# A change to a kernel

A Trainium2 kernel in raw Bass. Each change is traced through the code before it is run; then its result is given, and at the end why.

## The inputs

From the reference program:

~~~python
D_MODEL = 1024
BATCH = 1
SEQ = 256
DEPTH = 2
N_META = 16
N_MIXERS = 2
N_A_LAYERS = (DEPTH + 1) // 2
N_B_LAYERS = DEPTH // 2
DA_HEADS = 8
DA_HEAD_DIM = D_MODEL // (2 * DA_HEADS)
DA_V_DIM = 2 * DA_HEAD_DIM
Q_BLOCK = 128
SUBLN_EPS = 1e-5
RW_HEAD_DIM = 64
RW_HEADS = D_MODEL // RW_HEAD_DIM
RW_DECAY_LORA = 64
RW_AAA_LORA = 64
RW_GATE_LORA = 160
RW_N_MIX = 6
RW_LNX_EPS = 64e-5
D_FF = 2816
N_EXPERTS = 8
TOP_K = 2
D_FF_EXPERT = 3584
LN_EPS = 1e-5
DEEPNORM_ALPHA = (2.0 * DEPTH) ** 0.25
DEEPNORM_BETA = (8.0 * DEPTH) ** -0.25
N_EVEN = (DEPTH + 1) // 2
N_ODD = DEPTH // 2
MLA_HEADS = 8
MLA_Q_RANK = 384
MLA_KV_RANK = 256
MLA_NOPE = 64
MLA_ROPE = 32
MLA_V = 64
MLA_QK = MLA_NOPE + MLA_ROPE
RET_HEADS = 8
RET_DK = 64
RET_DV = 64
RET_CHUNK = 128
RET_DECAY_BASE = 5.0
GLA_HEADS = 4
GLA_DK = 128
GLA_DV = 256
GLA_GATE_RANK = 16
GLA_TAU = 16.0
GLA_CHUNK = 64
CONV_W = 3
ROPE_THETA = 10000.0
EPS = 1e-6
EVEN_OUT = MLA_HEADS * MLA_V + RET_HEADS * RET_DV
def setup_inputs(seed=0):
    out = dict(first_inputs(seed))
    for name, value in second_inputs(seed + 1).items():
        if name != "x":
            out[name + "_2"] = value
    return out
def setup_inputs(seed=0):
    import zlib
    import numpy as np
    out = dict(_drawn_inputs(seed))
    spreads = {}
    factors = {'attn_lam_k2': 5.596,
     'attn_subln_g': 2.674,
     'rw_k_k': 3.286,
     'rw_lnx_g': 3.473,
     'rw_lnx_b': 3.015,
     'mla_q_norm_2': 8.0,
     'mla_kv_norm_2': 8.0,
     'mla_q_head_norm_2': 8.0,
     'mla_k_head_norm_2': 8.0,
     'ret_out_norm_2': 18.808,
     'mix_norm_odd_2': 2.926,
     'gla_b_gate_fwd_2': 3.871,
     'gla_b_gate_bwd_2': 3.927,
     'gla_out_norm_2': 19.209,
     'ffn_conv_b_2': 13.97,
     'ffn_norm_2': 8.0}
    for name, (base, spread) in spreads.items():
        noise = np.random.default_rng([zlib.crc32(name.encode()), seed]).standard_normal(out[name].shape)
        drawn = base * np.exp(spread * noise) if base else spread * noise
        out[name] = __import__('jax').numpy.asarray(drawn.astype(out[name].dtype))
    for name, factor in factors.items():
        out[name] = (out[name] * factor).astype(out[name].dtype)
    return out
~~~

## The kernel

This version passes the check below. Parts that the changes do not touch are left out, as marked.

~~~python
import numpy as np
import concourse.bass as bass
from concourse import mybir
from contextlib import ExitStack, nullcontext
D, T0, T1, C = 1024, 272, 256, 56
FF, FE, NE = 2816, 3584, 8
ALPHA = float(4.0 ** 0.25)
LAM_INIT = 0.8 - 0.6 * float(np.exp(0.0))
BW = 3072
RING = 3
SLOTS = 2
PIECE = 1024
# ... lines 13 to 45 left out
    t += tiles_of("e_c", w, 8, cuts(640, 128))
    t += tiles_of("e_t", w, 8, E_T)
    t += tiles_of("e_g", w, 8, cuts(512, 128, 2208))
    t += tiles_of("uq", g("mla_w_uq_2", 0), 3, [(0, 384), (384, 384)])
    t += tiles_of("ukv", g("mla_w_ukv_2", 0), 2, [(0, 512), (512, 512)])
# ... lines 51 to 135 left out
    at, out = 0, {}
# ... lines 137 to 141 left out
    at, n = columns(items)
# ... lines 143 to 216 left out
        self.sem, self.n, self.at = sem, 0, {}
    def on(self, *key):
        self.n += 1
        if key:
            assert self.at.setdefault(key, self.n) == self.n, key
        return self.sem, 1
    def mark(self, *key):
        assert self.at.setdefault(key, self.n) == self.n, key
    def now(self):
        return self.sem, self.n
# ... lines 227 to 232 left out
    def wait_ge(self, *events):
        for sem, v in events:
            if v > self.past.get(id(sem), 0):
                self.eng.wait_ge(sem, v)
                self.past[id(sem)] = v
# ... lines 238 to 253 left out
        self.at, self.gone = {}, {}
# ... lines 255 to 264 left out
        self.at[key] = b
# ... lines 266 to 271 left out
    high, low, slot, before = {}, {}, {}, {}
    at = {"next": 0, "piece": 0, "low": None, "ahead": True}
# ... lines 274 to 321 left out
def build(nc, x_d, ws_d, par_d, con_d, dis_d, scn_d, rel_d, ow_d, moe_d, pos_d, out_d):
    fp32, i32, u32, f32r = mybir.dt.float32, mybir.dt.int32, mybir.dt.uint32, mybir.dt.float32r
    ALU, ACT, AX = mybir.AluOpType, mybir.ActivationFunctionType, mybir.AxisListType
    MUL, ADD, SUB, MAXO, MINO = ALU.mult, ALU.add, ALU.subtract, ALU.max, ALU.min
    ctx = ExitStack()
    with ctx:
# ... lines 328 to 334 left out
        par_t, con_t, pos_t = sb("par", [128, np_]), sb("con", [128, nc_]), sb("pos", [128, 8], i32)
        flag_t = sb("flag", [128, 8], i32)[:, 0:1]
        xt = sb("xt", [128, 8 * T0])
        AB = 8 * T0
        XW = AB + 112
        NL = 2 * SLOTS * BW + 4 * XW
# ... lines 341 to 346 left out
        scan_t = sb("scan_t", [128, NL])
# ... lines 348 to 357 left out
        arena = sb("arena", [128, NA])
        ps_t = ctx.enter_context(nc.psum_tensor("ps", [128, 8, 512], fp32))
        PS = ps_t[:, :, :]
        def par(n):
            return par_t[:, pc[n][0]:pc[n][0] + pc[n][1]]
        def con(n):
            return con_t[:, cc[n][0]:cc[n][0] + cc[n][1]]
        def cut(t, off, *shape):
            n = int(np.prod(shape))
            assert off + n <= t.shape[1], (off, shape, t.shape)
            v = t[:, off:off + n]
            if len(shape) == 2:
                v = v.rearrange("p (a b) -> p a b", a=shape[0])
            if len(shape) == 3:
                v = v.rearrange("p (a b c) -> p a b c", a=shape[0], b=shape[1])
            return v
        def at(off, *shape):
            return cut(arena, off, *shape)
        def bc(v, *shape):
            return v.broadcast_to([v.shape[0], *shape])
        def f32(v):
            return v.bitcast(fp32)
        pe, dv, ac, po = (Signal(sem(f"s_{n}_done")) for n in ("pe", "dve", "act", "pool"))
# ... lines 381 to 394 left out
        tiles = {}
# ... lines 396 to 404 left out
        def split_high(w, e, turn, *free, pieces=range(3)):
            for bi, p in high_at.get(turn, ()):
                if p not in pieces:
                    continue
                c = piece_of(bi, p)
                w.wait_ge(loaded(bi), *slot_free(bi), *free)
                e.activation(sh[slot_of[bi]][:, c], ring[:, bi % RING, c], ACT.Copy).then_inc(*ac.on("high", bi, p))
        def split_low(w, e, turn, *free, pieces=range(3)):
            for bi, p in low_at.get(turn, ()):
                if p in pieces:
                    c, s = piece_of(bi, p), slot_of[bi]
                    w.wait_ge(ac["high", bi, p], *slot_free(bi), *free)
                    e.tensor_tensor(sl[s][:, c], ring[:, bi % RING, c], f32(sh[s][:, c]), SUB).then_inc(*dv.on("low", bi, p))
# ... lines 418 to 576 left out
        X = cut(xt, 0, 8, T0)
# ... lines 578 to 606 left out
        def attention_pe(w, e):
# ... lines 608 to 641 left out
            def sums(i, hs):
# ... lines 643 to 666 left out
        def attention_dve(w, e):
            e.memset(PS, 0.0).then_inc(*dv.on("cleared"))
            for s in range(2):
                for v in (xh, xl):
                    e.memset(f32(v[s][:, AB:XW]), 0.0).then_inc(*dv.on())
# ... lines 672 to 692 left out
            for i in (1, 2):
                w.wait_ge(dv.now())
                e.tensor_tensor(lam_pr, par(f"lam_q{i}"), par(f"lam_k{i}"), MUL).then_inc(*dv.on())
                w.wait_ge(dv.now())
                e.tensor_reduce(lam[:, i - 1:i], lam_pr, AX.X, ADD).then_inc(*dv.on("lam dots", i))
# ... lines 698 to 702 left out
            e.tensor_scalar(lam[:, 6:7], par("subln"), 1.0 - LAM_INIT, None, MUL).then_inc(*dv.on())
            def soften(u):
                b, m = psum["scores", u], a_sm[u % NB]
                w.wait_ge(pe["scores", u], dv.now())
                e.tensor_reduce(m[:, 2:4], PS[:, b:b + 2, 0:T0], AX.X, MINO).then_inc(*dv.on("negmax", u))
# ... lines 708 to 746 left out
        def attention_act(w, e):
# ... lines 748 to 770 left out
            e.activation(lam[:, 2:4], lam[:, 0:2], ACT.Exp).then_inc(*ac.on("lam exp"))
# ... lines 772 to 779 left out
            def exps(u):
                b, i = psum["scores", u], u % NB
                E, m = a_ex[i], a_sm[i]
                w.wait_ge(dv["negmax", u], *([dv["weighed", u - NB]] if u >= NB else []))
# ... lines 784 to 788 left out
            def values(h):
                w.wait_ge(pe["values", h])
                e.activation(Oa[:, h, :], PS[:, psum["values", h], 0:T0], ACT.Copy).then_inc(*ac.on("values", h))
                e.activation(Qa[:, h, :], PS[:, psum["values", h], 0:T0], ACT.Square).then_inc(*ac.on("sub squares", h))
# ... lines 793 to 848 left out
        def ffn_dve(w, e):
            w.wait_ge(IN_PAR)
            e.tensor_scalar(own_share, par("mu00"), -1.0, 1.0, MUL, ADD).then_inc(*dv.on())
            w.wait_ge(dv.now())
            e.tensor_tensor(own_share, own_share, par("mu10"), SUB).then_inc(*dv.on("own share"))
# ... lines 854 to 932 left out
        def mix_dve(w, e, m, k, v, *free):
            w.wait_ge(dv["differences"], IN_PAR, *free)
            e.scalar_tensor_tensor(out=v, in0=DP[:, k, :], scalar=par(f"mu0{m}")[:, k:k + 1], in1=X[:, k, :], op0=MUL, op1=ADD).then_inc(*dv.on())
            w.wait_ge(dv.now())
            e.scalar_tensor_tensor(out=v, in0=DN[:, k, :], scalar=par(f"mu1{m}")[:, k:k + 1], in1=v, op0=MUL, op1=ADD).then_inc(*dv.on("mixed", m, k))
# ... lines 938 to 952 left out
        def mix_part(w, e, m, k):
            w.wait_ge(dv["mixed", m, k], pe["after", mix_free[m]])
# ... lines 955 to 961 left out
        def project_dve(w, e):
# ... lines 963 to 980 left out
            for n, i in enumerate(tiles["rkv2"]):
                w.wait_ge(ac["rkv1", n])
                e.tensor_scalar(KK[:, n, :], Kr[:, n, :], par("k_k")[:, n:n + 1], None, MUL).then_inc(*dv.on("kk", n))
# ... lines 984 to 996 left out
        def project_act(w, e):
            first_mix_act(w, e, 8)
            w.wait_ge(*bar("ffn"))
            for m, dst in enumerate((Rr, Kr, Vr)):
                for n, i in enumerate(tiles[f"rkv{m}"]):
# ... lines 1002 to 1004 left out
                    else:
                        w.wait_ge(dv["kk", n], *([pe["kk sum", n - 2]] if n > 1 else []))
                        e.activation(XS[:, n % 2, :], KK[:, n, :], ACT.Square).then_inc(*ac.on("kk square", n))
# ... lines 1008 to 1029 left out
        def project_pool(w, e):
            w.wait_ge(*bar("ffn"))
            w.wait_ge(pe["after", "rkv2"])
# ... lines 1033 to 1258 left out
        def scan_act(w, e):
            w.wait_ge(IN_SCN, IN_PAR)
            def steps(n):
                d = dirs[n]
                for hf in range(2):
                    d0 = slice(4 * hf, 4 * hf + 4)
                    t1, t2, cum = d.t1[hf], d.t2[hf], d.AR[:, 0, d0, :]
                    for name, dst, bias in (("w2", t1, f"w0{n}"), ("a2", t2, f"a0{n}")):
                        for i in range(4):
                            w.wait_ge(pe[name, n, hf, i])
                            e.activation(dst[:, i, :], PS[:, psum[name, n, hf, i], 0:T0], ACT.Sigmoid, bias=par(bias)[:, 4 * hf + i:4 * hf + i + 1]).then_inc(
                                *ac.on("sigmoid", name, n, hf, i))
                            psum.gone[name, n, hf, i] = [ac.now()]
                        if name == "a2":
                            w.wait_ge(ac.now(), dv["k_a rest"])
                            for i in range(4):
                                k = 4 * hf + i
                                e.activation(d.BK[:, 1, k, :], t2[:, i, :], ACT.Identity, scale=par("k_a")[:, k:k + 1], bias=ka_rest[:, k:k + 1]).then_inc(*ac.on())
# ... lines 1277 to 1279 left out
                    e.activation(d.AR[:, 1, d0, :], cum, ACT.Exp, scale=lam_w).then_inc(*ac.on("decay", n, hf))
                    w.wait_ge(dv["keys", n, hf])
                    e.activation(t2, cum, ACT.Exp, scale=-lam_w).then_inc(*ac.on("inverse decay", n, hf))
                    w.wait_ge(dv["shifted", n, hf])
                    e.activation(t1, t1, ACT.Exp, scale=lam_w).then_inc(*ac.on("decay before", n, hf))
# ... lines 1285 to 1328 left out
            def bonus():
                for k in range(8):
                    for n, v in ((0, VV[:, k, :]), (1, va1)):
                        w.wait_ge(pe["out a", n, k], dv["prepared", 1, 1], *([dv["out b", k - 1]] if n and k else []))
                        e.activation(v, PS[:, psum["out a", n, k], 0:T0], ACT.Sigmoid, bias=par(f"a0{n}")[:, k:k + 1]).then_inc(*ac.on("out a", n, k))
# ... lines 1334 to 1337 left out
                    e.activation(VV[:, k, :], VV[:, k, :], ACT.Identity, scale=par("k_a")[:, k:k + 1], bias=ka_rest2[:, k:k + 1]).then_inc(*ac.on("key of out", k))
# ... lines 1339 to 1350 left out
        def scan_dve(w, e):
            w.wait_ge(*bar("project"), IN_SCN, IN_PAR)
            for i, v in enumerate((ka_rest, ka_rest2)):
                e.tensor_scalar(v, par("k_a"), -1.0 - i, 1.0 + i, MUL, ADD).then_inc(*dv.on())
# ... lines 1355 to 1437 left out
                            e.tensor_tensor(d.S, d.S, decay, MUL).then_inc(*dv.on("S", *u))
                        else:
                            e.tensor_tensor(pairs(d.S), eights(b), pairs(decay), MUL).then_inc(*dv.on("S", *u))
# ... lines 1441 to 1454 left out
            def bonus():
                for k in range(8):
# ... lines 1457 to 1466 left out
                    e.scalar_tensor_tensor(out=va, in0=va, scalar=par("r_k")[:, k:k + 1], in1=Rr[:, k, :], op0=MUL, op1=MUL).then_inc(*dv.on("quad", k))
# ... lines 1468 to 1472 left out
                for k in range(8):
                    yield
                    w.wait_ge(ac["rwkv gate", k])
                    e.scalar_tensor_tensor(out=VV[:, k, :], in0=VV[:, k, :], scalar=par("lnx_b")[:, k:k + 1], in1=gate[:, k, :], op0=ADD, op1=MUL).then_inc(*dv.on())
# ... lines 1477 to 1486 left out
        def out_pe(w, e):
# ... lines 1488 to 1498 left out
            for k in range(8):
                b, free = psum.take(("y scale", k))
                w.wait_ge(*free, dv["y scales"], po["heads out"])
# ... lines 1502 to 1505 left out
        def out_act(w, e):
            w.wait_ge(*bar("scan"))
            for k in range(8):
                w.wait_ge(pe["centred", k])
                e.activation(SQ[:, k, :], PS[:, psum["centred", k], 0:T0], ACT.Square).then_inc(*ac.on("y square", k))
            split_high(w, e, "rwkv out")
            w.wait_ge(pe["y var"], IN_CON)
            e.activation(rs[0:16, :], PS[0:16, psum["y var",], 0:T0], ACT.Sqrt, bias=con("eps")[0:16, 2:3]).then_inc(*ac.on("y root"))
# ... lines 1514 to 1549 left out
        def out_pool(w, e):
            w.wait_ge(*bar("scan"))
            w.wait_ge(IN_CON)
            e.tensor_copy(heads_out[0:16], bc(con("ident")[0:16, 0:16, None], 16, 64)).then_inc(*po.on("heads out"))
            po.mark("out")
        T = T1
        XA = 8 * T
# ... lines 1557 to 1569 left out
        iota, before, ones = (m_con[:, mc[n][0]:mc[n][0] + 128] for n in ("iota", "lt", "ones"))
# ... lines 1571 to 1610 left out
        def router_pe(w, e):
# ... lines 1612 to 1631 left out
            w.wait_ge(*free, IN_MOE, dv["gates"])
# ... lines 1633 to 1651 left out
        def router_dve(w, e):
# ... lines 1653 to 1657 left out
            for j in range(2):
                w.wait_ge(pe["logits", j])
                e.tensor_tensor(lg[:, j, :], PS[:, psum["logits", j], 0:8], par("b_router"), ADD).then_inc(*dv.on())
                psum.gone["logits", j] = [dv.now()]
            w.wait_ge(dv.now())
            e.tensor_reduce(s1[:, 0:2], lg, AX.X, MAXO).then_inc(*dv.on())
            w.wait_ge(dv.now())
            e.tensor_tensor(lg, lg, bc(s1[:, 0:2, None], 2, 8), SUB).then_inc(*dv.on("logits less max"))
            w.wait_ge(ac["router exp"])
            e.tensor_reduce(s1[:, 0:2], lg, AX.X, ADD).then_inc(*dv.on())
# ... lines 1668 to 1670 left out
            e.tensor_tensor(lg, lg, bc(s1[:, 2:4, None], 2, 8), MUL).then_inc(*dv.on())
# ... lines 1672 to 1678 left out
                e.tensor_tensor(g2[:, j], g2[:, j], con("before").rearrange("p (e j) -> p e j", e=8), MUL).then_inc(*dv.on())
# ... lines 1680 to 1682 left out
            e.tensor_reduce(s8, gq, AX.X, ADD).then_inc(*dv.on())
# ... lines 1684 to 1688 left out
            e.tensor_reduce(s1[:, 0:2], gt, AX.X, ADD).then_inc(*dv.on())
# ... lines 1690 to 1692 left out
            e.tensor_tensor(gt, gt, bc(s1[:, 2:4, None], 2, 8), MUL).then_inc(*dv.on("gates"))
# ... lines 1694 to 1699 left out
            e.tensor_reduce(s1[:, 4:5], m_pos[:, 16:24], AX.X, MAXO).then_inc(*dv.on())
# ... lines 1701 to 1715 left out
        def router_act(w, e):
            w.wait_ge(dv["logits less max"])
            e.activation(lg, lg, ACT.Exp).then_inc(*ac.on("router exp"))
            for j in range(2):
                src = PS[:, psum["by token", j]:psum["by token", j] + 2, :]
                w.wait_ge(pe["by token", j], pe["after", "rw_o"])
# ... lines 1722 to 1984 left out
        X2 = cut(xt, 0, 8, T)
# ... lines 1986 to 1997 left out
        def summed(d):
            b = psum["summed", d // 2]
            return PS[:, b, 256 * (d % 2):256 * (d % 2) + 256], par("ln_g11")[:, d:d + 1], par("ln_b11")[:, d:d + 1]
        def moe_end_dve(w, e):
            w.wait_ge(*bar("experts"), IN_PAR)
            for j in range(2):
                e.tensor_reduce(row[:, j:j + 1], YA[:, j, :], AX.X, ADD).then_inc(*dv.on())
                w.wait_ge(dv.now())
                e.tensor_scalar(row[:, 2 + j:3 + j], row[:, j:j + 1], -1.0 / 1024, None, MUL).then_inc(*dv.on("minus mean", j))
            split_low(w, e, "after moe", pieces=(0,))
# ... lines 2008 to 2014 left out
            for p in (1, 3):
# ... lines 2016 to 2022 left out
                if p == 1:
                    split_low(w, e, "after moe", pieces=(1,))
            split_low(w, e, "after moe", pieces=(2,))
            dv.mark("moe")
        def moe_end_act(w, e):
            w.wait_ge(pe["experts"], IN_PAR, IN_CON)
            split_high(w, e, "after moe", pieces=(0, 1))
            w.wait_ge(*bar("experts"))
            e.activation(row[:, 10:11], con("o1024")[:, 0:1], ACT.Sqrt).then_inc(*ac.on())
            for j in range(2):
                w.wait_ge(dv["minus mean", j])
                e.activation(row_squares[:, j, :], YA[:, j, :], ACT.Square, bias=row[:, 2 + j:3 + j], accum_out=row[:, 4 + j:5 + j]).then_inc(*ac.on("row squares", j))
            w.wait_ge(ac["row squares", 1])
            e.activation(row[:, 6:8], row[:, 4:6], ACT.Sqrt, scale=1.0 / 1024, bias=con("eps")[:, 0:1]).then_inc(*ac.on("row root"))
            split_high(w, e, "after moe", pieces=(2,))
            for p in range(4):
                if p % 2 == 0:
                    w.wait_ge(pe["summed", p])
                    for d in (2 * p, 2 * p + 1):
                        src, g, b = summed(d)
                        e.activation(X2[:, d, :], src, ACT.Identity, bias=b, scale=g).then_inc(*ac.on("n_even", "input", d))
# ... lines 2044 to 2052 left out
        class Scaled:
# ... lines 2054 to 2057 left out
            def gain(self, k):
                return par(self.key)[:, k:k + 1]
# ... lines 2060 to 2062 left out
            def square_act(self, w, e, k):
                e.activation(self.tmp[:, k, :], self.src[:, k, :], ACT.Square).then_inc(*ac.on(self.key, "square", k))
# ... lines 2065 to 2071 left out
            def scale_act(self, w, e):
                w.wait_ge(pe[self.key, "var"], IN_CON)
                e.activation(self.scale, PS[:, psum[self.key, "var"], 0:T], ACT.Sqrt, bias=con("eps")[:, 1:2]).then_inc(*ac.on(self.key, "root"))
# ... lines 2075 to 2091 left out
        CQ, head_rows = at(o, 5, T), at(o + 8 * T, 8, 64)
        QF = at(o, 8, T)
        o += 10 * T
        RG = at(o, 4, T)
        o += 4 * T
        QM, KM = at(o, 2, 8, 96), at(o + 1536, 2, 8, 96)
        pool_o = o
        o += 3072
# ... lines 2100 to 2106 stand in the diff
        posf = at(o, 8)
        o += 8
        tw = [at(o + 64 * i, 2, 32) for i in range(3)]
        o += 192
        tabs = {}
        for hlf in (16, 32):
            for fn in ("sin", "cos"):
                tabs[fn, hlf] = at(o, 2, hlf)
# ... lines 2115 to 2120 left out
        rt, rt2 = cut(arena, 0, 4, 8, 32), cut(arena, 1280, 4, 8, 32)
        ss = e_small[:, 0:64].rearrange("p (r m h) -> p r m h", r=2, m=4)
        heads = {"k": (KM, "n_kh", 0), "q": (QM, "n_qh", 2)}
        RF = HN
        e_P = [at(pool_o + 512 * i, 2, T) for i in range(3)]
# ... lines 2126 to 2129 left out
        e_scale = 96.0 ** -0.5
# ... lines 2131 to 2134 left out
        x_cq, x_ckv = Parts("mla q", 0, 3, T, 1), Parts("mla kv", 0, 2, T, 1, off=3 * T)
# ... lines 2136 to 2139 left out
        def rope(w, e, s, w4, v, h, hlf, j):
            c = bc(tabs["cos", hlf][:, j, None, :], h, hlf)
            d = bc(tabs["sin", hlf][:, j, None, :], h, hlf)
            x1, x2 = v[:, :, 0:hlf], v[:, :, hlf:2 * hlf]
            p = [w4[:, i, 0:h, 0:hlf] for i in range(4)]
            w.wait_ge(s.now())
            for out, a, b in ((p[0], x1, c), (p[1], x2, d), (p[2], x2, c), (p[3], x1, d)):
                e.tensor_tensor(out, a, b, MUL).then_inc(*s.on())
            w.wait_ge(s.now())
            e.tensor_tensor(x1, p[0], p[1], SUB).then_inc(*s.on())
            e.tensor_tensor(x2, p[2], p[3], ADD).then_inc(*s.on())
        def even_pe(w, e):
            for n, i in enumerate(tiles["e_c"]):
                linear_tile_pe(w, e, "e_c", n, i, x_even, T)
# ... lines 2154 to 2157 left out
            linear_tile_pe(w, e, "e_g", 0, tiles["e_g"][0], x_even, T)
# ... lines 2159 to 2166 left out
            for n in range(1, 4):
                linear_tile_pe(w, e, "e_g", n, tiles["e_g"][n], x_even, T)
            pe.mark("after", "e_g")
            linear_t_pe(w, e, "uq", x_cq, SP2)
            linear_t_pe(w, e, "ukv", x_ckv, SP2)
# ... lines 2172 to 2178 left out
            for a in ("q", "k"):
                M = heads[a][0]
                for j in range(2):
                    for q in range(2):
                        b, free = psum.take(("mla turned", a, j, q))
                        w.wait_ge(*free, dv["heads", a])
                        for h in range(4):
                            last = tr(e, PS[0:96, b, 128 * h:128 * h + 128], M[:, j, 4 * q + h, :])
                        last.then_inc(*pe.on("mla turned", a, j, q))
            def mscore(h):
                b, free = psum.take(("mla score", h))
                w.wait_ge(*free, ac["mla turned", "k", 1, 0], dv["mla turned", "k", 1, 1])
                for j in range(2):
                    last = e.matmul(PS[:, b, T * j:T * j + T], QF[0:96, h, 128 * j:128 * j + 128], KF[0:96, h, :], start=True, stop=True)
                last.then_inc(*pe.on("mla score", h))
            def mturn(h):
                b, free = psum.take(("mla p", h))
                w.wait_ge(*free, dv["mla weighed", h])
                for j in range(2):
                    for k in range(2):
                        last = tr(e, PS[:, b, 256 * k + 128 * j:256 * k + 128 * j + 128], e_P[h % 3][:, j, 128 * k:128 * k + 128])
                last.then_inc(*pe.on("mla p", h))
            def mvalues(g):
                b, free = psum.take(("mla values", g))
                w.wait_ge(*free, ac["mla p", 2 * g + 1])
# ... lines 2204 to 2207 left out
                last.then_inc(*pe.on("mla values", g))
# ... lines 2209 to 2238 left out
            b, free = psum.take(("ret squares",))
# ... lines 2240 to 2243 left out
            last.then_inc(*pe.on("ret squares"))
            for k in range(4):
                b, free = psum.take(("ret scale", k))
                w.wait_ge(*free, dv["ret scales"], po["head rows"])
                e.matmul(PS[:, b, 0:T], head_rows[0:8, 2 * k:2 * k + 2, :].rearrange("p a b -> p (a b)"), e_small[0:8, :], start=True, stop=True).then_inc(*pe.on("ret scale", k))
            linear_pe(w, e, "e_o", x_eo, T)
            pe.mark("even")
        def even_act(w, e):
            for n in range(4):
                hlf, fn = TABLES[n]
                w.wait_ge(dv["angle", n])
                e.activation(tabs[fn, hlf], tw[2][:, :, 0:hlf], ACT.Sin).then_inc(*ac.on("table", n))
                if n < 2:
# ... lines 2257 to 2264 stand in the diff
            for n, i in enumerate(tiles["e_t"]):
                split_high(w, e, i)
                if n == 0:
                    n_kv.part_act(w, e, 1)
                    for k, name in enumerate(("th_f", "th_b")):
                        e.activation(lgm[:, 4 * k, :], par(name), ACT.Exp, scale=-float(np.log(2.0))).then_inc(*ac.on("gamma", k))
                if n == 1:
# ... lines 2272 to 2278 left out
            for n, i in enumerate(tiles["e_g"]):
                split_high(w, e, i)
                if n == 3:
                    split_high(w, e, tiles["uq"][0])
# ... lines 2283 to 2285 left out
            e.activation(lr_scale, PS[:, psum["low rank",], 0:4], ACT.Sqrt, bias=con("eps")[:, 1:2]).then_inc(*ac.on("low rank root"))
            psum.gone["low rank",] = [ac.now()]
            def head_root(a):
                m = heads[a][2]
                w.wait_ge(dv["head sums", a])
                e.activation(ss[:, 1, m:m + 2], ss[:, 0, m:m + 2], ACT.Sqrt, scale=1.0 / 96, bias=con("eps")[:, 1:2]).then_inc(*ac.on("head roots", a))
            w.wait_ge(dv["low rank scale"])
            for n, i in enumerate(tiles["uq"]):
                if n:
                    split_high(w, e, i)
                for j in range(2):
                    w.wait_ge(pe["uq", n, j])
# ... lines 2298 to 2306 stand in the diff
                    v, r = PS[:, psum["ukv", n, j], 0:512].rearrange("p (h c) -> p h c", h=4), lr_scale[:, 2 + j:3 + j]
                    w.wait_ge(pe["ukv", n, j])
# ... lines 2309 to 2319 stand in the diff
                    w.wait_ge(pe["ret turned", j, q])
                    e.activation(RF[:, 4 * q:4 * q + 4, 128 * j:128 * j + 128], PS[:, psum["ret turned", j, q], :].rearrange("p (h t) -> p h t", h=4), ACT.Copy).then_inc(
# ... lines 2322 to 2327 stand in the diff
                            w.wait_ge(pe["mla turned", a, j, q])
                            e.activation(F[0:96, 4 * q:4 * q + 4, 128 * j:128 * j + 128],
                                         PS[0:96, psum["mla turned", a, j, q], :].rearrange("p (h t) -> p h t", h=4), ACT.Copy).then_inc(*ac.on("mla turned", a, j, q))
                            psum.gone["mla turned", a, j, q] = [ac.now()]
            def mrest(h):
                w.wait_ge(pe["mla p", h], *([pe["mla values", (h - 3) // 2]] if h > 2 else []))
                e.activation(e_PT[h % 3], PS[:, psum["mla p", h], :].rearrange("p (k t) -> p k t", k=2), ACT.Copy).then_inc(*ac.on("mla p", h))
                psum.gone["mla p", h] = [ac.now()]
            def mvalues(g):
                w.wait_ge(pe["mla values", g])
                e.activation(CA[:, g, :], PS[:, psum["mla values", g], 0:T], ACT.Copy).then_inc(*ac.on("mla values", g))
                psum.gone["mla values", g] = [ac.now()]
                w.wait_ge(ac.now(), pe["after", "e_g"])
                high_part(e, x_eo, g, CA[:, g:g + 1, :])
            def mexp(h):
# ... lines 2343 to 2349 stand in the diff
                if h < 8:
                    mexp(h)
                if h > 3 and h % 2 == 0:
                    mvalues((h - 4) // 2)
                if h > 1:
                    mrest(h - 2)
            def decays(g):
                w.wait_ge(dv["distances", g])
                e.activation(Dt[g % 3], Dt[g % 3], ACT.Exp).then_inc(*ac.on("decays", g))
            def rvalues(g):
                w.wait_ge(pe["ret values", g])
                e.activation(TMP[:, 4 + g, :], PS[:, psum["ret values", g], 0:T], ACT.Square).then_inc(*ac.on("ret square", g))
# ... lines 2362 to 2369 left out
            w.wait_ge(pe["ret squares"])
            e.activation(e_small[0:8, :], PS[0:8, psum["ret squares",], 0:T], ACT.Sqrt, bias=con("eps")[0:8, 1:2]).then_inc(*ac.on("ret root"))
            psum.gone["ret squares",] = [ac.now()]
# ... lines 2373 to 2375 left out
            for n, i in enumerate(tiles["e_o"]):
                split_high(w, e, i)
                n_conv[0].part_act(w, e, n, pe["after", "ukv"])
            ac.mark("even")
        def even_dve(w, e):
            w.wait_ge(dv.now(), IN_POS, IN_CON)
            e.tensor_copy(posf[:, 0:2], pos_t[:, 0:2]).then_inc(*dv.on())
            def angle(i):
# ... lines 2384 to 2393 left out
                e.tensor_scalar(n_, n_, 12582912.0, None, SUB).then_inc(*dv.on())
                w.wait_ge(dv.now(), *([ac["table", i - 1]] if i else []))
                e.scalar_tensor_tensor(out=r, in0=n_, scalar=-6.28125, in1=a, op0=MUL, op1=ADD).then_inc(*dv.on())
                w.wait_ge(dv.now())
                e.scalar_tensor_tensor(out=r, in0=n_, scalar=-float(np.float32(2 * np.pi - 6.28125)), in1=r, op0=MUL, op1=ADD).then_inc(*dv.on())
                w.wait_ge(dv.now())
                e.tensor_scalar(r, r, 2 * np.pi * ph, None, ADD).then_inc(*dv.on())
                w.wait_ge(dv.now())
                e.tensor_scalar(r, r, 3.1415925, -3.1415925, ALU.min, ALU.max).then_inc(*dv.on("angle", i))
            for n in range(4):
# ... lines 2404 to 2410 stand in the diff
                if n:
                    norm, k = low_rank[n - 1]
                    norm.part_dve(w, e, k)
            n_even.by_token_dve(w, e, e_token)
            n_kv.part_dve(w, e, 1)
            w.wait_ge(dv.now())
            for n, i in enumerate(tiles["e_t"]):
                split_low(w, e, i)
# ... lines 2419 to 2435 left out
                        e.tensor_tensor(l, l, d, SUB).then_inc(*dv.on())
            def silu(n):
                w.wait_ge(ac["gate", n])
                e.tensor_tensor(RG[:, n, :], RG[:, n, :], TMP[:, n, :], MUL).then_inc(*dv.on())
            for n, i in enumerate(tiles["e_g"]):
                split_low(w, e, i)
                w.wait_ge(pe["e_g", n])
                e.tensor_tensor(RG[:, n, :], PS[:, psum["e_g", n], 0:T], e_small, MUL).then_inc(*dv.on("gate in", n))
# ... lines 2444 to 2452 stand in the diff
            w.wait_ge(dv.now(), ac["e_t", 0])
            for j in range(2):
                e.tensor_copy(KM[:, j, :, 64:96], bc(KRO[:, j, None, :], 8, 32)).then_inc(*dv.on())
            dv.mark("shared key")
# ... lines 2457 to 2487 stand in the diff
                    *dv.on("mla turned", "k", j, 1))
                psum.gone["mla turned", "k", j, 1] = [dv.now()]
            def mweigh(h):
                m = e_sm[h % 3]
                w.wait_ge(ac["mla exps", h])
                e.reciprocal(m[:, 6:8], m[:, 4:6]).then_inc(*dv.on())
                w.wait_ge(dv.now())
                e.tensor_tensor(e_P[h % 3], e_P[h % 3], bc(m[:, 6:8, None], 2, T), MUL).then_inc(*dv.on("mla weighed", h))
            for h in range(9):
                if h < 8:
                    v, m = PS[:, psum["mla score", h], :].rearrange("p (j t) -> p j t", j=2), e_sm[h % 3]
# ... lines 2499 to 2505 stand in the diff
                    low_part(w, e, x_eo, (h - 6) // 2, CA[:, (h - 6) // 2:(h - 6) // 2 + 1, :])
            def distances(g):
                D = Dt[g % 3]
                w.wait_ge(pe["ret values", g - 3] if g > 2 else pe["mla values", 3] if g else pe["mla p", 7])
                for c in range(2):
                    h = 2 * g + c
                    e.tensor_scalar(D[:, c], reln, lgb[:, h:h + 1], None, MUL).then_inc(*dv.on())
                    w.wait_ge(dv.now())
                    e.scalar_tensor_tensor(out=D[:, c], in0=relp, scalar=lgf[:, h:h + 1], in1=D[:, c], op0=MUL, op1=ADD).then_inc(*dv.on())
                dv.mark("distances", g)
            w.wait_ge(pe["mla p", 7], IN_REL)
# ... lines 2517 to 2527 left out
            for k in range(4):
                w.wait_ge(ac["ret values", k])
                e.scalar_tensor_tensor(out=CR[:, k, :], in0=OR[:, k, :], scalar=par("n_ret")[:, k:k + 1], in1=RG[:, k, :], op0=MUL, op1=MUL).then_inc(*dv.on())
# ... lines 2531 to 2539 left out
            for n, i in enumerate(tiles["e_o"]):
                split_low(w, e, i)
# ... lines 2542 to 2546 left out
        def even_pool(w, e):
            w.wait_ge(ac["e_t", 4], dv["e_t", 4], ac["table", 3])
            for half in range(2):
                for j in range(2):
                    rope(w, e, po, rt2, RQK[:, j, 512 * half:512 * half + 512].rearrange("p (h c) -> p h c", h=8), 8, 32, j)
# ... lines 2552 to 2554 left out
            e.tensor_copy(head_rows[0:8], bc(con("ident")[0:8, 0:8, None], 8, 64)).then_inc(*po.on("head rows"))
            w.wait_ge(pe["mla score", 7])
# ... lines 2557 to 2559 left out
        squares, c_scale = cut(ca, 0, 8, T), cut(ca, XA, T)
        n_conv = [Scaled(f"n_ffn{i}", X2, Parts(f"conv{i}", i, 8, T, 1), squares, c_scale) for i in range(2)]
        def conv(n_):
# ... lines 2563 to 2565 left out
            gp = [cut(ar, oo + 258 * j, 258) for j in range(2)]
            oo += 516
            cv, sg, ub = ([cut(ar, oo + 512 * a + 256 * j, 256) for j in range(2)] for a in range(3))
# ... lines 2569 to 2577 left out
            def conv_act(w, e):
# ... lines 2579 to 2582 left out
                for n, i in enumerate(tiles[up]):
                    f, s = n // 2, n // 2 % 2
                    split_high(w, e, i)
                    if n % 2 == 0:
# ... lines 2587 to 2589 left out
                        e.activation(cv[s], gp[s][:, 0:256], ACT.Identity, scale=par(f"cw{n_}0")[:, f:f + 1]).then_inc(*ac.on(stage, "tap", f))
                    else:
# ... lines 2592 to 2595 left out
                        e.activation(sg[s], cv[s], ACT.Sigmoid, bias=par(f"cb{n_}")[:, f:f + 1]).then_inc(*ac.on(stage, "sigmoid", f))
                finish(21)
                for n, i in enumerate(tiles[dn]):
                    split_high(w, e, i)
                    if n_ == 0:
                        n_odd.part_act(w, e, n, pe["after", "e_o"])
                ac.mark(stage)
            def conv_dve(w, e):
# ... lines 2604 to 2607 left out
                def finish(f):
                    s = f % 2
                    w.wait_ge(ac[stage, "sigmoid", f])
                    e.scalar_tensor_tensor(out=cv[s], in0=cv[s], scalar=par(f"cb{n_}")[:, f:f + 1], in1=sg[s], op0=ADD, op1=MUL).then_inc(*dv.on())
# ... lines 2612 to 2616 left out
                for n, i in enumerate(tiles[up]):
                    f, s = n // 2, n // 2 % 2
                    split_low(w, e, i)
# ... lines 2620 to 2629 left out
                    e.scalar_tensor_tensor(out=cv[s], in0=gp[s][:, 1:257], scalar=par(f"cw{n_}1")[:, f:f + 1], in1=cv[s], op0=MUL, op1=ADD).then_inc(*dv.on())
                    w.wait_ge(dv.now())
                    e.scalar_tensor_tensor(out=cv[s], in0=gp[s][:, 2:258], scalar=par(f"cw{n_}2")[:, f:f + 1], in1=cv[s], op0=MUL, op1=ADD).then_inc(
# ... lines 2633 to 2635 left out
                for n, i in enumerate(tiles[dn]):
                    split_low(w, e, i)
# ... lines 2638 to 2658 left out
        g_x0, g_x2 = 2 * SLOTS * BW, 2 * SLOTS * BW + 2 * XW
        KEs = [at(o, 4, T), cut(scan_t, g_x2, 4, T)]
        QBs = [at(o + 4 * T * (i + 1), 4, T) for i in range(2)]
        o += 12 * T
        QCs = [cut(scan_t, g_x0 + 4 * T * i, 4, T) for i in range(2)]
        AT = cut(scan_t, g_x2 + 4 * T, 2, 4, 64)
# ... lines 2665 to 2682 left out
        def odd_pe(w, e):
# ... lines 2684 to 2757 left out
            last.then_inc(*pe.on("gla squares"))
# ... lines 2759 to 2765 left out
        def odd_act(w, e):
# ... lines 2767 to 2784 left out
            for n in range(2):
                w.wait_ge(ac.now())
                e.activation(ab[n], ab[n], ACT.Exp, scale=-1.0).then_inc(*ac.on())
            for n in range(2):
                w.wait_ge(ac.now())
                e.activation(ab[n], ab[n], ACT.Ln, bias=1.0).then_inc(*ac.on("decay log", n))
# ... lines 2791 to 2797 left out
            for n in range(2):
                la = MID_LAST[n][1]
                w.wait_ge(dv["gla cumulated", n])
                e.activation(Exs[n], Bcs[n], ACT.Exp).then_inc(*ac.on("gla exp 0", n))
                e.activation(lsts[n].rearrange("p a c -> p (a c)"), c4(Bcs[n])[:, :, la], ACT.Exp).then_inc(*ac.on("gla last", n))
                gate_in(2 + n)
            for k in (1, 2, 3):
                for n in range(2):
                    w.wait_ge(dv[f"gla exponent {k}", n])
                    e.activation(Exs[n], Bcs[n] if k > 1 else Exs[n], ACT.Exp, scale=-1.0 if k == 3 else 1.0).then_inc(*ac.on(f"gla exp {k}", n))
# ... lines 2808 to 2828 left out
            for h in range(4):
                e.activation(g_TMP[:, 2 * h:2 * h + 2, :], OG[:, 2 * h:2 * h + 2, :], ACT.Square).then_inc(*ac.on("gla square", h))
            w.wait_ge(pe["gla squares"])
            e.activation(g_rs[0:4, :], PS[0:4, psum["gla squares",], 0:T], ACT.Sqrt, bias=con("eps")[0:4, 1:2]).then_inc(*ac.on("gla root"))
# ... lines 2833 to 2839 left out
        def odd_dve(w, e):
# ... lines 2841 to 2864 left out
            for n in range(2):
                for h in range(4):
                    w.wait_ge(pe["decay", n, h])
                    e.tensor_scalar(LA[n][:, h, :], PS[:, psum["decay", n, h], 0:T], par(("b_gf", "b_gb")[n])[:, h:h + 1], None, ADD).then_inc(*dv.on())
# ... lines 2869 to 2887 left out
            for n in range(2):
# ... lines 2889 to 2892 left out
                e.tensor_tensor(c4(Exs[n]), bc(c4(Bcs[n])[:, :, la:la + 1], 16, 64), c4(Bcs[n]), SUB).then_inc(*dv.on("gla exponent 1", n))
                split_low(w, e, tiles["o_g"][2 + n])
            for n in range(2):
# ... lines 2896 to 2898 left out
                e.tensor_tensor(c4(Bcs[n]), c4(Bcs[n]), bc(mid[:, :, None], 16, 64), SUB).then_inc(*dv.on())
# ... lines 2900 to 2915 left out
            e.copy_predicated(at_, bc(con("gm1")[:, None, :], 8, 64).bitcast(u32), score[1]).then_inc(*dv.on("gla scores"))
            psum.gone["gla score", 1] = [dv.now()]
            w.wait_ge(ac["o_g", 7])
            e.tensor_tensor(RGo, RGo, bc(g_small[:, None, :], 8, T), MUL).then_inc(*dv.on("gate scaled"))
# ... lines 2920 to 2935 left out
            for h in range(4):
                w.wait_ge(ac["gla square", h])
                for k in (2 * h, 2 * h + 1):
                    e.scalar_tensor_tensor(out=OG[:, k, :], in0=OG[:, k, :], scalar=par("n_gla")[:, k:k + 1], in1=RGo[:, k, :], op0=MUL, op1=MUL).then_inc(*dv.on())
# ... lines 2940 to 2943 left out
            for h in range(4):
                b = psum["gla scales",] + h // 2
                g = OG[:, 2 * h:2 * h + 2, :]
                e.tensor_tensor(g, g, bc(PS[:, b, None, T * (h % 2):T * (h % 2) + T], 2, T), MUL).then_inc(*dv.on("gla gated", h))
# ... lines 2948 to 3009 left out
        def sp_program(w, e):
            e.dma_start(xt[:, :].rearrange("p (n t) -> p n t", n=8), x_d).then_inc(s_in["x"], 16)
            off = 0
            for bi, (b, n) in enumerate(blocks):
# ... lines 3014 to 3039 left out
                if bi == 1:
                    e.dma_start(con_t[:, :], con_d).then_inc(s_in["con"], 16)
                    e.dma_start(par_t[:, :], par_d).then_inc(s_in["par"], 16)
# ... lines 3043 to 3093 left out
~~~

## The check

Each version is built for the chip and then run in the instruction-level simulator with its race detector on. The run must end, and the outputs must be finite and agree with the reference within bounds. A version can fail by a data race, a semaphore race, a deadlock, NaN or inf, wrong values, a read of memory that it has not written, or a refusal by the build. The simulator fills memory that was never written with NaN and refuses most reads of bytes that still belong to an earlier tile.

## Change 1, to the kernel above

~~~diff
--- before.py
+++ after.py
@@ -2100,7 +2100,7 @@
         VM = at(o, 2, 8, 64)
         o += 1024
         KF = at(o, 8, T)
-        head_squares = [at(o + 768 * j, 8, 96) for j in range(2)]
+        head_squares = {"q": [at(768 * j, 8, 96) for j in range(2)], "k": [at(o + 768 * j, 8, 96) for j in range(2)]}
         o += XA
         e_small = at(o, T)
         o += T
@@ -2257,8 +2257,10 @@
                     split_high(w, e, tiles["e_c"][n])
             n_even.scale_act(w, e)
             for n, i in enumerate(tiles["e_c"]):
-                if n > 1:
+                if 1 < n < 4:
                     split_high(w, e, i)
+                if n == 3:
+                    split_high(w, e, tiles["e_c"][4])
                 if n:
                     norm, k = low_rank[n - 1]
                     norm.part_act(w, e, k)
@@ -2298,9 +2300,9 @@
                     e.activation(QM[:, j, 4 * n:4 * n + 4, :], PS[:, psum["uq", n, j], 0:384].rearrange("p (h c) -> p h c", h=4), ACT.Identity,
                                  scale=lr_scale[:, j:j + 1]).then_inc(*ac.on())
                     psum.gone["uq", n, j] = [ac.now()]
-            w.wait_ge(ac.now())
+            w.wait_ge(ac.now(), dv["gates silu"])
             for j in range(2):
-                e.activation(head_squares[j], QM[:, j], ACT.Square).then_inc(*ac.on("head squares", "q", j))
+                e.activation(head_squares["q"][j], QM[:, j], ACT.Square).then_inc(*ac.on("head squares", "q", j))
             for n, i in enumerate(tiles["ukv"]):
                 split_high(w, e, i)
                 for j in range(2):
@@ -2309,11 +2311,9 @@
                     e.activation(KM[:, j, 4 * n:4 * n + 4, 0:64], v[:, :, 0:64], ACT.Identity, scale=r).then_inc(*ac.on())
                     e.activation(VM[:, j, 4 * n:4 * n + 4, :], v[:, :, 64:128], ACT.Identity, scale=r).then_inc(*ac.on())
                     psum.gone["ukv", n, j] = [ac.now()]
-                if n == 0:
-                    head_root("q")
             w.wait_ge(ac.now(), dv["shared key"])
             for j in range(2):
-                e.activation(head_squares[j], KM[:, j], ACT.Square).then_inc(*ac.on("head squares", "k", j))
+                e.activation(head_squares["k"][j], KM[:, j], ACT.Square).then_inc(*ac.on("head squares", "k", j))
             head_root("k")
             for j in range(2):
                 for q in range(2):
@@ -2322,6 +2322,8 @@
                         *ac.on("ret turned", j, q))
                     psum.gone["ret turned", j, q] = [ac.now()]
             for a, F in (("q", QF), ("k", KF)):
+                if a == "k":
+                    head_root("q")
                 for j in range(2):
                     for q in range(2):
                         if a == "q" or q == 0:
@@ -2343,7 +2345,7 @@
                 v, m = PS[:, psum["mla score", h], :].rearrange("p (j t) -> p j t", j=2), e_sm[h % 3]
                 w.wait_ge(dv["mla negmax", h], *([pe["mla p", h - 3]] if h > 2 else []))
                 for j in range(2):
-                    e.activation(e_P[h % 3][:, j, :], v[:, j, :], ACT.Exp, bias=m[:, 2 + j:3 + j], scale=e_scale, accum_out=m[:, 4 + j:5 + j]).then_inc(*ac.on())
+                    e.activation(e_P[h % 3][:, j, :], v[:, j, :], ACT.Exp, bias=m[:, 2 + j:3 + j], scale=ss[:, 1, 2 + j, h:h + 1], accum_out=m[:, 4 + j:5 + j]).then_inc(*ac.on())
                 ac.mark("mla exps", h)
                 psum.gone["mla score", h] = [ac.now()]
             for h in range(10):
@@ -2404,7 +2406,10 @@
                 angle(n)
             n_even.scale_dve(w, e)
             for n, i in enumerate(tiles["e_c"]):
-                split_low(w, e, i)
+                if n < 4:
+                    split_low(w, e, i)
+                if n == 3:
+                    split_low(w, e, tiles["e_c"][4])
                 w.wait_ge(pe["e_c", n], dv["n_even", "scale"])
                 e.tensor_tensor(CQ[:, n, :], PS[:, psum["e_c", n], 0:T], e_small, MUL).then_inc(*dv.on(low_rank[n][0].key, "input", low_rank[n][1]))
                 psum.gone["e_c", n] = [dv.now()]
@@ -2444,9 +2449,10 @@
                 psum.gone["e_g", n] = [dv.now()]
                 if n:
                     silu(n - 1)
+            split_low(w, e, tiles["uq"][0], pieces=(0, 1))
             w.wait_ge(ac["low rank root"])
             e.reciprocal(lr_scale, lr_scale).then_inc(*dv.on("low rank scale"))
-            split_low(w, e, tiles["uq"][0])
+            split_low(w, e, tiles["uq"][0], pieces=(2,))
             silu(3)
             dv.mark("gates silu")
             split_low(w, e, tiles["uq"][1])
@@ -2457,31 +2463,35 @@
             def head_sums(a, j):
                 m = heads[a][2] + j
                 w.wait_ge(ac["head squares", a, j])
-                e.tensor_reduce(ss[:, 0, m, :], head_squares[j], AX.X, ADD).then_inc(*dv.on("head sums", a) if j else dv.on())
+                e.tensor_reduce(ss[:, 0, m, :], head_squares[a][j], AX.X, ADD).then_inc(*dv.on("head sums", a) if j else dv.on())
             def head_scales(a):
                 m = heads[a][2]
                 w.wait_ge(ac["head roots", a])
                 e.reciprocal(ss[:, 1, m:m + 2], ss[:, 1, m:m + 2]).then_inc(*dv.on())
-            def head_norm(a):
+            def head_turn(a, j):
                 M, g, m = heads[a]
-                for j in range(2):
-                    v = M[:, j]
-                    w.wait_ge(dv.now())
-                    e.tensor_tensor(v, v, bc(ss[:, 1, m + j, :, None], 8, 96), MUL).then_inc(*dv.on())
-                    w.wait_ge(dv.now())
-                    e.tensor_tensor(v, v, bc(par(g)[:, None, :], 8, 96), MUL).then_inc(*dv.on())
-                    rope(w, e, dv, rt, v[:, :, 64:96], 8, 16, j)
-                dv.mark("heads", a)
+                v = M[:, j]
+                w.wait_ge(dv.now())
+                e.tensor_tensor(v, v, bc(par(g)[:, None, :], 8, 96), MUL).then_inc(*dv.on())
+                rope(w, e, dv, rt, v[:, :, 64:96], 8, 16, j)
             for j in range(2):
-                head_sums("q", j)
-            split_low(w, e, tiles["ukv"][0])
-            head_scales("q")
-            split_low(w, e, tiles["ukv"][1])
-            head_norm("q")
+                w.wait_ge(ac["head squares", "q", j])
+                head_turn("q", j)
+                split_low(w, e, tiles["ukv"][j])
+            dv.mark("heads", "q")
             for j in range(2):
                 head_sums("k", j)
             head_scales("k")
-            head_norm("k")
+            for j in range(2):
+                w.wait_ge(dv.now())
+                e.tensor_tensor(KM[:, j], KM[:, j], bc(ss[:, 1, j, :, None], 8, 96), MUL).then_inc(*dv.on())
+                head_turn("k", j)
+            dv.mark("heads", "k")
+            for j in range(2):
+                head_sums("q", j)
+            head_scales("q")
+            w.wait_ge(dv.now())
+            e.tensor_scalar(ss[:, 1, 2:4], ss[:, 1, 2:4], e_scale, None, MUL).then_inc(*dv.on())
             for j in range(2):
                 w.wait_ge(pe["mla turned", "k", j, 1])
                 e.tensor_copy(KF[0:96, 4:8, 128 * j:128 * j + 128], PS[0:96, psum["mla turned", "k", j, 1], :].rearrange("p (h t) -> p h t", h=4)).then_inc(
@@ -2499,7 +2509,7 @@
                     w.wait_ge(pe["mla score", h], dv.now())
                     e.tensor_reduce(m[:, 0:2], v, AX.X, MAXO).then_inc(*dv.on())
                     w.wait_ge(dv.now())
-                    e.tensor_scalar(m[:, 2:4], m[:, 0:2], -e_scale, None, MUL).then_inc(*dv.on("mla negmax", h))
+                    e.scalar_tensor_tensor(out=m[:, 2:4], in0=m[:, 0:2], scalar=-1.0, in1=ss[:, 1, 2:4, h], op0=MUL, op1=MUL).then_inc(*dv.on("mla negmax", h))
                 if 1 <= h < 9:
                     mweigh(h - 1)
                 if h > 5 and h % 2 == 0:
~~~

### Trace

1. Hunks in order.
 - `head_squares` becomes a dict. "q" moves to `at(768 * j, 8, 96)`, arena columns 0..768 and 768..1536. "k" keeps its place inside the KF bytes.
 - ACT and DVE: the split of `tiles["e_c"][4]` moves to trip n == 3.
 - ACT: the q squares also wait for `dv["gates silu"]` and write the new place.
 - ACT: `head_root("q")` leaves the ukv loop and moves before the k part of the turned copies. The k squares use the "k" place.
 - ACT: Exp takes `scale=ss[:, 1, 2 + j, h:h + 1]`.
 - DVE: the low split of `uq[0]` is cut into pieces (0, 1) and (2,).
 - DVE: `head_norm` becomes `head_turn`. q is turned unscaled; k is summed, scaled and turned; then q is summed, rooted and multiplied by `e_scale`.
 - DVE: the negated maximum becomes a `scalar_tensor_tensor` with `ss[:, 1, 2:4, h]`.

2. e_c splits. At n == 3 both engines split tile 3 and then tile 4. High pieces wait on `loaded(bi)` and `slot_free(bi)`, low pieces on `ac["high", bi, p]`. ACT issues the highs of turn 4 in the same trip n == 3, so the low wait is met by an instruction ahead of ACT's later work. `slot_free` looks back at PE's use of the slot's former block. The slot plan is in left-out lines; no printed wait closes a cycle.

3. uq[0] pieces. `pieces=(0, 1)` followed by `pieces=(2,)` covers range(3) once each, so each "low" key is registered once. Only the reciprocal `lr_scale` comes between them, and it touches other bytes.

4. Is folding the q scale sound mathematically? The score has q tokens on its partitions: `QF[0:96, h, 128 * j:128 * j + 128]` is the stationary operand. The factor of token and head sits at `ss[:, 1, 2 + j, h]`, a [128, 1] column for half j. Gain and rotation are linear within a head, so a positive per-head factor commutes with them. The bias is -max * ss and the scale is ss with `e_scale` included, so the exponent agrees with the old one. A [P, 1] scale pointer is legal by the Trainium skill's ScalarE page. For the STT, m[:, 0:2] and ss[:, 1, 2:4, h] are both [128, 2], and one input view is strided. That is legal.

5. Does Exp see the finished scale? ACT waits `dv["mla negmax", h]`, which is later on DVE than the multiply by `e_scale`. The STT itself is preceded by a wait on `dv.now()`. Both are ordered.

6. Deadlock through the moved root? ACT order: k squares, `head_root("k")`, ret turned, q turned copies, `head_root("q")`, k turned copies. DVE order: heads q, sums k, scales k (waits head roots k), heads k, sums q, scales q (waits head roots q), then the turned copy of k. PE's q transposes need only heads q, and its k transposes need heads k. ACT at `head_root("q")` waits for sums q, which depends on head roots k, issued earlier. No cycle appears.

7. Who else uses arena 0..1536 while the q squares live? The printed line is `rt, rt2 = cut(arena, 0, 4, 8, 32), cut(arena, 1280, 4, 8, 32)`, and `at(off, ...)` is `cut(arena, off, ...)`. So rt is arena 0..1024 and rt2 is 1280..2304. Square q[0] is 0..768 and square q[1] is 768..1536. Both scratch areas overlap the squares.

8. First DVE trip, j = 0. `w.wait_ge(ac["head squares", "q", 0])`, then `head_turn("q", 0)`: the gain product on QM[:, 0], then `rope(w, e, dv, rt, v[:, :, 64:96], 8, 16, 0)`. The four products are `w4[:, i, 0:8, 0:16]`, at columns 256 * i + 32 * h + 0..15. For i = 3 this is 768..783, 800..815, up to 992..1007. Those columns belong to `head_squares["q"][1]`.
 ACT writes that tile in `e.activation(head_squares["q"][j], QM[:, j], ACT.Square)` at j = 1, event "head squares", "q", 1. Has DVE waited for that event? The only waits before the product are event ("q", 0) and `dv.now()`; the wait for ("q", 1) stands at the top of the next trip. Does ACT's j = 1 square wait for DVE's product? Its only wait is `ac.now(), dv["gates silu"]`, which precedes head_turn. Two engines write the same bytes with nothing ordering them either way.

9. Could an earlier DVE wait cover ACT's second square? Events before that point are `ac["e_t", 0]`, `ac["low rank root"]` and the gate activations, all older on ACT. `split_low(w, e, tiles["ukv"][j])`, which waits on high pieces issued after the squares, comes after head_turn. `split_low(w, e, tiles["uq"][1])` waits on no high issued after the squares. It stays uncovered.

10. Even with a lucky order, what does the sum read? `head_sums("q", j)` now runs after four ropes through rt: q 0, q 1, k 0, k 1. By then half the columns of 0..1024 hold rotation products of k, some possibly negative. The reduction over 96 columns then gives wrong norms, and the Sqrt could receive a negative value. That is a second consequence, reached later.

11. The Pool side. `even_pool` ropes RQK through rt2, products at 1280 + 256 * i + 32 * h + 0..31, so i = 0 lies on 1280..1536, the tail of square q[1]. It starts after `ac["e_t", 4]`, `dv["e_t", 4]` and `ac["table", 3]`. ACT's squares wait for no po event in the printed lines; the left-out ones may contain such a wait, so this stands as possible only.

12. QM itself: q squares of half j are awaited before half j's in-place gain product. That access is ordered. The k squares still sit in KF bytes: the k sums precede heads k, and with it the PE transposes, so KF is not overwritten early.

13. Weighing. The unordered write pair at arena 768..1008, ACT square q[1] against DVE's fourth rope product of half 0, follows from printed lines on every schedule and comes before the late sum. The corrupted q norms (wrong values, possibly NaN) are also certain but met afterwards. The race detector should report the overlap first.

Verdict before the run: it fails with a data race (chance of passing: 3 in 100).

### Result

The version failed with a data race.

~~~text
RaceCondition: Single-core race (core 0)
WRITE(arena) without proper synchronization with prior op READ(arena) which is Pool instruction #55, but this WRITE is only synchronized with Pool instructions through #31.
Prior Instruction I-52982 :  PL TensorTensor wait:S[s_pool_done]>=46 out=[dt.float32@arena_set+6208:[[18016, 128], [64, 8], [1, 32]]] in=[dt.float32@arena_set+1280:[[18016, 128], [1, 256]], dt.float32@arena_set+1536:[[18016, 128], [1, 256]]] op=AluOpType.subtract  update:S[s_pool_done]++1
Current Instruction I-51025 : ACT Activation out=[dt.float32@arena_set+768:[[18016, 128], [1, 768]]] in=[dt.float32@arena_set+11584:[[18016, 128], [1, 768]], 0, 1, 0] func=ActivationFunctionType.Square  update:S[s_act_done]++1
~~~

## Trying a fix

Step 11: Pool's subtract I-52982 reads `rt2` products from 1280; ACT's Square I-51025 writes `head_squares["q"][1]`, 768 to 1536, synchronized through Pool #31, not #55. Steps 8 and 10 add `rt`. Squares back in KF bytes, summed before turning, avoid both; k squares wait for those sums.

~~~diff
--- before.py
+++ after.py
@@ -2101,5 +2101,5 @@
         o += 1024
         KF = at(o, 8, T)
-        head_squares = {"q": [at(768 * j, 8, 96) for j in range(2)], "k": [at(o + 768 * j, 8, 96) for j in range(2)]}
+        head_squares = {a: [at(o + 768 * j, 8, 96) for j in range(2)] for a in ("q", "k")}
         o += XA
         e_small = at(o, T)
@@ -2312,5 +2312,5 @@
                     e.activation(VM[:, j, 4 * n:4 * n + 4, :], v[:, :, 64:128], ACT.Identity, scale=r).then_inc(*ac.on())
                     psum.gone["ukv", n, j] = [ac.now()]
-            w.wait_ge(ac.now(), dv["shared key"])
+            w.wait_ge(ac.now(), dv["shared key"], dv["head sums", "q"])
             for j in range(2):
                 e.activation(head_squares["k"][j], KM[:, j], ACT.Square).then_inc(*ac.on("head squares", "k", j))
@@ -2476,5 +2476,6 @@
                 rope(w, e, dv, rt, v[:, :, 64:96], 8, 16, j)
             for j in range(2):
-                w.wait_ge(ac["head squares", "q", j])
+                head_sums("q", j)
+            for j in range(2):
                 head_turn("q", j)
                 split_low(w, e, tiles["ukv"][j])
@@ -2488,6 +2489,4 @@
                 head_turn("k", j)
             dv.mark("heads", "k")
-            for j in range(2):
-                head_sums("q", j)
             head_scales("q")
             w.wait_ge(dv.now())
~~~

The q squares leave both rotation areas. DVE sums both halves before it turns QM, and ACT rewrites the KF bytes only after those sums, so no wait cycle appears. The late root, reciprocal and folded Exp scale stay. The q rotation now starts earlier in `rt`, behind DVE's silu work. What remains is a left-out user of `rt` or `ss`, or a fault in the moved splits that the first race hid; both look unlikely. Chance of passing: 84 in 100.

The patched version passed the check.

The pass confirms that squares in KF bytes, summed before `head_turn`, meet no race; no hunk was run alone, and the patched version was not run on a chip. It cures the fault. It gives up the late q sums; the late root and folded scale stay. "The q rotation now starts earlier" holds against the kernel before the change only: in the failing version it started before the second square was awaited. The kept `dv["gates silu"]` wait is likely more order than this place needs.

## Why change 1 failed

The deciding rule, from the message and the Trainium skill's overview, is that engines run independently, so a write that reuses bytes must be ordered after their last use, here Pool's subtract. Before the change the q squares lay outside both rotation areas, and `head_root("q")` made ACT wait for the q sums before the k squares.

A chip could be harmed: a square landing between Pool's product and its subtract would spoil the rotation. That was not run on a chip.

The trace in hindsight. The forecast of a data race was right, though the pair it ranked first is not the reported one. Steps 7 and 11 reached the reported overlap: `rt2` at 1280..2304 against square q[1] at 768..1536. Step 11 rested on left-out lines and kept it "as possible only"; the message settles that as a real missing order.

Step 13 is false in "The race detector should report the overlap first", meaning DVE's fourth product at 768..1008. The report names Pool's read.

The DVE pair of steps 8 and 9 stands by the code: columns 768 to 1007, with no wait between them. Step 10's overwritten sums also stand; no run showed either. The patched version has neither, since its q squares are outside `rt` and are summed before the first rope. It keeps the moved splits of step 2 as the change made them, and its pass settles that doubt.

To carry over. When a scratch buffer is moved onto bytes at a fixed arena offset, list every engine's scratch over those columns and check that the new writer is ordered after the last read or write of each, and that every later writer is ordered after the last read of the new data.
